# A change to a kernel

A Trainium2 kernel in Tile for eight cores. Each change is traced through the code before it is run; then its result is given, and at the end why.

## The inputs

From the reference program:

~~~python
D_MODEL = 1024
BATCH = 1
SEQ = 512
DEPTH = 1
HEAD_DIM = 64
NSA_HEADS = 8
NSA_KV_GROUPS = 2
NSA_HPG = NSA_HEADS // NSA_KV_GROUPS
CMP_BLOCK = 32
CMP_STRIDE = 16
CMP_HIDDEN = 256
SEL_BLOCK = 64
SEL_TOPK = 16
NSA_WINDOW = 512
Q_BLOCK = 128
FORCE_SCORE = 1e6
DIL_GROUPS = ((128, 1), (512, 4), (2048, 16))
DIL_HPG = 4
DIL_HEADS = DIL_HPG * len(DIL_GROUPS)
DIL_BLOCK = 128
D_FF = -(-8 * D_MODEL // (3 * 256)) * 256
NSA_Q = NSA_HEADS * HEAD_DIM
NSA_KV = 3 * 2 * NSA_KV_GROUPS * HEAD_DIM
NSA_GATE = NSA_HEADS * 3
DIL_QKV = 3 * DIL_HEADS * HEAD_DIM
MERGE_GATE = 2 * D_MODEL
IN_SPLITS = tuple(int(c) for c in np.cumsum([NSA_Q, NSA_KV, NSA_GATE, DIL_QKV]))
D_IN = NSA_Q + NSA_KV + NSA_GATE + DIL_QKV + MERGE_GATE
NSA_OUT = NSA_HEADS * HEAD_DIM
DIL_OUT = DIL_HPG * HEAD_DIM
N_ALIBI = NSA_HEADS + DIL_HEADS
EPS = 1e-6
NEG_INF = -1e30
TINY = 1e-30
kernel_name = "hybrid_nsa_dilated_alibi_trunk"
_drawn_inputs = setup_float32
def setup_float32(seed: int = 0) -> dict:
    key = jax.random.key(0)
    ks = jax.random.split(key, 16)
    def nrm(k, shape, fan):
        return jax.random.normal(k, shape, jnp.float32) * (fan ** -0.5)
    def gain(k, shape):
        return 1.0 + 0.01 * jax.random.normal(k, shape, jnp.float32)
    return {
        "x": jax.random.normal(ks[0], (BATCH, SEQ, D_MODEL), jnp.float32),
        "norm_mix": gain(ks[1], (DEPTH, D_MODEL)),
        "w_in": nrm(ks[2], (DEPTH, D_MODEL, D_IN), D_MODEL),
        "pe_k": 0.1 * jax.random.normal(ks[3], (DEPTH, CMP_BLOCK, HEAD_DIM), jnp.float32),
        "pe_v": 0.1 * jax.random.normal(ks[4], (DEPTH, CMP_BLOCK, HEAD_DIM), jnp.float32),
        "w_ck1": nrm(ks[5], (DEPTH, CMP_BLOCK * HEAD_DIM, CMP_HIDDEN), CMP_BLOCK * HEAD_DIM),
        "w_ck2": nrm(ks[6], (DEPTH, CMP_HIDDEN, HEAD_DIM), CMP_HIDDEN),
        "w_cv1": nrm(ks[7], (DEPTH, CMP_BLOCK * HEAD_DIM, CMP_HIDDEN), CMP_BLOCK * HEAD_DIM),
        "w_cv2": nrm(ks[8], (DEPTH, CMP_HIDDEN, HEAD_DIM), CMP_HIDDEN),
        "w_up_nsa": nrm(ks[9], (DEPTH, NSA_OUT, D_MODEL), NSA_OUT),
        "w_up_dil": nrm(ks[10], (DEPTH, DIL_OUT, D_MODEL), DIL_OUT),
        "w_out": nrm(ks[11], (DEPTH, D_MODEL, D_MODEL), D_MODEL),
        "norm_ffn": gain(ks[12], (DEPTH, D_MODEL)),
        "w_ffn_in": nrm(ks[13], (DEPTH, D_MODEL, 2 * D_FF), D_MODEL),
        "w_ffn_out": nrm(ks[14], (DEPTH, D_FF, D_MODEL), D_FF),
        "norm_final": gain(ks[15], (D_MODEL,)),
    }
def setup_float32(seed=0):
    import zlib
    import numpy as np
    out = dict(_drawn_inputs(seed))
    spreads = {}
    factors = {'norm_mix': 8.0, 'pe_k': 8.0, 'pe_v': 10.514, 'norm_ffn': 33.077, 'norm_final': 32.717}
    for name, (base, spread) in spreads.items():
        noise = np.random.default_rng([zlib.crc32(name.encode()), seed]).standard_normal(out[name].shape)
        drawn = base * np.exp(spread * noise) if base else spread * noise
        out[name] = __import__('jax').numpy.asarray(drawn.astype(out[name].dtype))
    for name, factor in factors.items():
        out[name] = (out[name] * factor).astype(out[name].dtype)
    return out
def setup_inputs():
    return {k: jnp.asarray(v).astype(jnp.bfloat16) for k, v in setup_float32(0).items()}
~~~

## The kernel

This version passes the check below. Parts that the changes do not touch are left out, as marked.

~~~python
import contextlib
import numpy as np
import ml_dtypes
from concourse import mybir
import concourse.bass as bass
from concourse.libnrt import PhysicalAddress, get_dma_mask_from_physical, logical_to_physical_core_id
from concourse.kernels.custom_comms.operand import DstId, remote_transfer
BF = mybir.dt.bfloat16
F16 = mybir.dt.float16
F32 = mybir.dt.float32
ALU = mybir.AluOpType
ACTF = mybir.ActivationFunctionType
AX = mybir.AxisListType
NEG = -1e30
NULL = -1e29
GROUPS = [list(range(8))]
Q, K0, KC, Q0, Q1, Q2, K1, K2, KS, KW = 0, 512, 1024, 1056, 1312, 1568, 1824, 2080, 2336, 2848
QKW, AUGW = 2336, 3360
def input_shard_spec():
    return {}
def _hilo(v):
    hi = v.astype(np.float16)
    lo = (v - hi.astype(np.float64)).astype(np.float16)
    return hi, lo
# ... lines 25 to 30 left out
    def qa(c, off, slope, tt):
        hi, lo = _hilo(-slope * tt)
        aug[c, 0, off:off + len(tt)] = 1
        aug[c, 1, off:off + len(tt)] = 1
        aug[c, 2, off:off + len(tt)] = hi
        aug[c, 3, off:off + len(tt)] = lo
    def ka(c, off, slope, tt):
        hi, lo = _hilo(slope * tt)
        aug[c, 0, off:off + len(tt)] = hi
        aug[c, 1, off:off + len(tt)] = lo
        aug[c, 2, off:off + len(tt)] = 1
        aug[c, 3, off:off + len(tt)] = 1
# ... lines 43 to 72 left out
    same = ((p[:, None] % 32) == (p[None, :] % 32)).astype(np.float32)
# ... lines 74 to 79 left out
def _p2p(tc, cc, sem, plan):
    for arm in tc.SwitchCoreId([mybir.EngineType.Pool], n=256):
        base = arm.logical - arm.logical % 8
        items = plan(arm.logical % 8)
        per = 16 // len(items)
        taken, sends = 0, []
        for d, dst, src in items:
            pd = logical_to_physical_core_id(base + d, arm.node_id_4, trn_type="TRN2")
            free = get_dma_mask_from_physical(arm.pa.phys, pd) & ~taken
            mask = sum(1 << e for e in [e for e in range(16) if free >> e & 1][:per])
            taken |= mask
            pa = PhysicalAddress.from_phys(pd, node_id=arm.node_id_4)
            sends.append(remote_transfer(dst_ids=[DstId(rid=pa.rid, pnc=pa.pnc)], dma_engine_mask=mask,
                                         remote_sem=sem.sem, src=src, dst=dst))
        cc.remote_dma_fused(sends)
# ... lines 95 to 108 left out
def kernel(tc, ins, outs):
    with tc.manual_schedule():
        _body(tc, ins, outs)
def _body(tc, ins, outs):
# ... lines 113 to 116 left out
    w_in = ins["w_in"][0]
    V, A, P, T, SY = nc.vector, nc.scalar, nc.gpsimd, nc.tensor, nc.sync
    with tc.sbuf_pool(name="sb", bufs=1) as sb, tc.psum_pool(name="ps", bufs=7) as pp:
        cnt = [0]
        def bank(shape, dt=F32):
            cnt[0] += 1
            return pp.tile(shape, dt, name=f"bk{cnt[0]}", tag="bk", bufs=7)
        def st(shape, dt, name, tag=None):
            return sb.tile(shape, dt, name=name, tag=tag or name)
        def mm(o, l, r, s, e):
            T.matmul(o, l, r, start=s, stop=e, skip_group_check=True)
        issued = []
        def ld(dst, src, win=None):
            d = SY.dma_start(out=dst, in_=src)
            issued.append(d.ins)
            if win:
                tc.add_manual_dep(d.ins, issued[-1 - win].name,
                                  mybir.DependencyInfo(mybir.DependencyClass.Sync, mybir.DependencyReason.DATA),
                                  reason="bounded prefetch")
# ... lines 136 to 139 left out
        ld(idb[:], id_t[:])
        ld(gl[0:8, :], ins["norm_mix"][0].rearrange("(k p) -> k p", p=128))
        ld(gl[8:16, :], ins["norm_ffn"][0].rearrange("(k p) -> k p", p=128))
        for a in range(1, 4):
            ld(xt[:, a, :], ins["x"][0, a * 128:(a + 1) * 128, :])
        pid = SY.partition_id()
        mem = pid % 4
        hoff = (pid // 2) * 64
        goff = 512 + (pid // 4) * 64
        dlv = w_in[:, 1304:3608].rearrange("(k p) (b c) -> p k b c", p=128, c=256)
        def ldw(dst, off, n, win=None):
            ld(dst, w_in[:, bass.ds(off, n)].rearrange("(k p) c -> p k c", p=128), win)
        wA = st([128, 8, 128], BF, "wA")
        wV = st([128, 8, 99], BF, "wV")
        wD = st([128, 8, 6, 64], BF, "wD")
        wD2 = st([128, 8, 2, 64], BF, "wD2")
        wM = st([128, 8, 256], BF, "wM")
        ldw(wA[:, :, 0:64], goff + (mem + mem // 3) * 128, 64)
        ldw(wA[:, :, 64:128], pid * 64, 64)
        ldw(wV[:, :, 0:32], goff + 384 + (mem // 2) * 256 + (mem % 2) * 32, 32)
        ld(wV[:, :, 32:96], dlv[:, :, 6, bass.ds(hoff, 64)])
        ldw(wV[:, :, 96:99], 1280 + pid * 3, 3)
        pel = st([8, 128], BF, "pel")
        ld(pel[:, 0:64], ins["pe_k"][0, bass.ds(mem * 8, 8), :])
        ld(pel[:, 64:128], ins["pe_v"][0, bass.ds(mem * 8, 8), :])
        for b, jj in enumerate((0, 1, 2, 4, 3, 5)):
            ld(wD[:, :, b, :], dlv[:, :, jj, bass.ds(hoff, 64)], 7 if b < 3 else 6)
        QK = st([68, QKW], F16, "QK")
        KG = st([68, 2, 512], F16, "KG")
        ld(QK[64:68, :], aug_t[bass.ds(pid * 4, 4), 0:QKW])
        ld(KG[64:68, :, :], aug_t[bass.ds(pid * 4, 4), QKW:AUGW].rearrange("p (b c) -> p b c", b=2))
        for b in range(2):
            ld(wD2[:, :, b, :], dlv[:, :, 7 + b, bass.ds(hoff, 64)], 5)
        mk = st([128, 384 + 640], BF, "mk")
        ld(mk[:, 384:], masks_t[:])
        wide, dmask, triT, tri4T = mk[:, 0:512], mk[:, 384:640], mk[:, 640:768], mk[:, 768:896]
        ident, nident, cmN = idb[:, 0:128], idb[:, 128:256], mk[:, 896:1024]
        wc = st([128, 8, 256], BF, "wc")
        for i, nm in enumerate(("w_ck1", "w_cv1")):
            ld(wc[i * 64:(i + 1) * 64, :, :],
               ins[nm][0][bass.ds(mem * 512, 512), :].rearrange("(l d) c -> d l c", d=64))
        wc2 = st([128, 2, 2, 64], BF, "wc2")
        for i, nm in enumerate(("w_ck2", "w_cv2")):
            ld(wc2[:, i, :, :], ins[nm][0].rearrange("(k p) c -> p k c", p=128))
        dmt = st([128, 642], BF, "dmt")
        ld(dmt[:], dm_t[bass.ds((pid % 2) * 128, 128), :])
        ldw(wM[:], 3608 + pid * 256, 256)
        ptab = st([128, 160], F32, "ptab")
        ld(ptab[:], pair_t[:])
        pairm, tokm = ptab[:, 0:128], ptab[:, 128:160]
        xo = st([128, 2, 256], BF, "xo")
        xov = ins["x"][0, bass.ds(pid * 64, 64), :].rearrange("(h t) (q n) -> q t h n", h=2, q=4)
        W = 4
        wup = st([128, 8, 1024], BF, "wup")
        for q in range(4):
            ld(wup[0:64, 2 * q:2 * q + 2, :], ins["w_up_nsa"][0][q * 128:(q + 1) * 128, :].rearrange("(r p) c -> p r c", p=64), W)
        for q in range(2):
            ld(wup[64:128, 2 * q:2 * q + 2, :], ins["w_up_dil"][0][q * 128:(q + 1) * 128, :].rearrange("(r p) c -> p r c", p=64), W)
        tiles = (0, 2, 4, 6, 1, 3, 5, 7)
        wo = st([128, 8, 1024], BF, "wo")
        for j in tiles[:6]:
            ld(wo[:, j, :], ins["w_out"][0][j * 128:(j + 1) * 128, :], W)
        for q in range(4):
            ld(xo[q * 32:(q + 1) * 32, :, :], xov[q])
        wg = st([128, 8, 2, 352], BF, "wg")
        fv = ins["w_ffn_in"][0].rearrange("(k p) (b c) -> p k b c", p=128, c=2816)
        wf = st([128, 3, 1024], BF, "wf")
        g3 = st([128, 256], BF, "g3")
        def after(inst):
            tc.add_manual_dep(issued[-1], inst.name,
                              mybir.DependencyInfo(mybir.DependencyClass.Sync, mybir.DependencyReason.DATA),
                              reason="exchange first")
        def load_wo(inst):
            for j in tiles[6:]:
                ld(wo[:, j, :], ins["w_out"][0][j * 128:(j + 1) * 128, :])
                after(inst)
        wg_pieces = [(q, b) for q in range(2) for b in range(2)]
        def load_wg(inst, pieces):
            for q, b in pieces:
                ld(wg[:, q * 4:q * 4 + 4, b, :], fv[:, q * 4:q * 4 + 4, b, bass.ds(pid * 352, 352)])
                after(inst)
        def load_wf(inst):
            for kt, n in enumerate((128, 128, 96)):
                ld(wf[0:n, kt, :], ins["w_ffn_out"][0][bass.ds(pid * 352 + kt * 128, n), :])
                after(inst)
            for q in range(4):
                ld(g3[q * 32:(q + 1) * 32, :], ins["norm_final"][q * 256:(q + 1) * 256].unsqueeze(0).to_broadcast([32, 256]))
        warm = st([1, 2], F32, "warm")
        V.memset(warm[:], 0.0)
# ... lines 229 to 241 left out
        V.memset(vD0[:, :, 64:65], 1.0)
        vD1 = st([128, 2, 2, 65], BF, "vD1")
        V.memset(vD1[:, :, :, 64:65], 1.0)
        vca = st([32, 65], BF, "vca")
# ... lines 246 to 248 left out
        CC = st([128, 544], F16, "CC")
# ... lines 250 to 252 left out
        pwarm = pp.tile([128, 384], F32, name="pwarm", tag="warm", bufs=1)
        def keep_busy(n):
            for _ in range(n):
                mm(pwarm[:], ones[:], mk[:, 0:384], True, True)
        keep_busy(6)
        VR = st([128, 4, 128], BF, "VR")
        hrecv = st([128, 4, 128], F16, "hrecv")
        yT = st([128, 8, 64], BF, "yT")
# ... lines 261 to 281 left out
        hT = [st([128, 8, 128], F16, f"hT{a}") for a in range(4)]
        hO = st([128, 8, 2, 128], F16, "hO")
# ... lines 284 to 288 left out
        def norm(a):
            V.tensor_scalar(xs[:, a, :], xt[:, a, :], rr[:, a:a + 1], None, ALU.mult)
            pts[a] = [bank([128, 4, 128], F16) for _ in range(2)]
            for k in range(8):
                T.transpose(pts[a][k // 4][:, k % 4, :], xs[:, a, k * 128:(k + 1) * 128], id16[:])
        def evac(a, h):
            ks = slice(4 * h, 4 * h + 4)
            V.tensor_tensor(hT[a][:, ks, :], pts[a][h][:], gT[:, ks].unsqueeze(2).to_broadcast([128, 4, 128]), ALU.mult)
        def evac_act(a, h):
            for k in range(4 * h, 4 * h + 4):
                A.mul(hT[a][:, k, :], pts[a][h][:, k % 4, :], gT[:, k:k + 1])
        def ownc(a):
            src = hT[a][:].rearrange("p k (j r h) -> p h k r j", r=2, h=2)[:, bass.ds(par, 1), :, :, :]
            P.tensor_copy(hO[:, :, :, a * 32:(a + 1) * 32], src.rearrange("p a k r j -> p (a k) r j"))
        def proj_qk(a):
            for k in range(8):
                mm(pA[:, a * 128:(a + 1) * 128], wA[:, k, :], hT[a][:, k, :], k == 0, k == 7)
        def proj_v(a):
            for k in range(8):
                mm(pV[:, a, :], hT[a][:, k, :], wV[:, k, :], k == 0, k == 7)
# ... lines 309 to 345 left out
        def kdst(i):
            return (CC[0:64, 0:512], CC[64:128, 0:512], KG[0:64, 0, :], KG[0:64, 1, :])[i]
# ... lines 348 to 354 left out
        PT = st([128, 2, 1280], BF, "PT")
        ms = [st([128, 1280], F32, f"ms{b}") for b in range(2)]
        PR = [st([128, 1280], BF, f"PR{b}") for b in range(2)]
        nm = st([128, 2, 4], F32, "nm")
        blk = lambda a: 64 * a * (a + 1)
        def scores(br, a):
            n = 128 * (a + 1)
            ps = bank([128, 512])
            mm(ps[:, 0:n], QK[:, Q + a * 128:Q + (a + 1) * 128], KG[:, br - 1, 0:n], True, True)
            return ps
        def row_max(br, a, ps):
            n = 128 * (a + 1)
            V.tensor_tensor_reduce(out=ms[br - 1][:, blk(a):blk(a) + n], in0=ps[:, 0:n], in1=wide[:, 384 - 128 * a:512],
                                   scale=1.0, scalar=-3e38, op0=ALU.add, op1=ALU.max, accum_out=mx[:, br, a:a + 1])
        def neg(br, a):
            V.tensor_scalar(nm[:, br - 1, a:a + 1], mx[:, br, a:a + 1], -1.0, None, ALU.mult)
        def row_maxes(br, pss):
            for a in range(4):
                row_max(br, a, pss[a])
                if a:
                    neg(br, a - 1)
            neg(br, 3)
        def exps(br, tiles):
            for a in tiles:
                c = slice(blk(a), blk(a + 1))
                A.activation(PR[br - 1][:, c], ms[br - 1][:, c], ACTF.Exp, bias=nm[:, br - 1, a:a + 1])
        def flips(br, tiles):
            ps = bank([128, 1024], BF)
            c0 = blk(tiles[0])
            n = blk(tiles[-1] + 1) - c0
            for b in range(n // 128):
                T.transpose(ps[:, b * 128:(b + 1) * 128], PR[br - 1][:, c0 + b * 128:c0 + (b + 1) * 128], ident)
            return c0, n, ps
        def flipped(br, f, eng):
            c0, n, ps = f
            dst = PT[:, br - 1, c0:c0 + n]
            if eng is A:
                A.copy(dst, ps[:, 0:n])
            else:
                eng.tensor_copy(dst, ps[:, 0:n])
        def pvs(br):
            po = bank([128, 4, 65])
            for a in range(4):
                for kb in range(a + 1):
                    c = blk(a) + kb * 128
                    mm(po[:, a, :], PT[:, br - 1, c:c + 128], vN[:, kb, br - 1, :], kb == 0, kb == a)
            return po
        ppe = bank([128, 8], BF)
        T.transpose(ppe[:], pel[:], ident[0:8, 0:8])
        peT = st([128, 8], F16, "peT")
        A.copy(peT[:], ppe[:])
        pDq = [bank([128, 256]) for _ in range(2)]
        pDk = [bank([128, 512]) for _ in range(2)]
        for m0 in range(2):
            for k in range(8):
                mm(pDq[m0][:], wD[:, k, 2 * m0:2 * m0 + 2, :], hO[:, k, :, :], k == 0, k == 7)
        def k0_mm(a, k, b, c0, first, last):
            mm(pDk[b][b * 64:b * 64 + 64, c0:c0 + 128], wD[:, k, 4, :], hT[a][:, k, :], first, last)
        for k in range(8):
            mm(pDk[0][0:64, 0:256], wD[:, k, 5, :], hO[:, k, :, :], k == 0, k == 7)
            k0_mm(0, k, 1, 0, k == 0, k == 7)
            k0_mm(1, k, 1, 128, False, k == 7)
        sc1 = [scores(1, a) for a in range(4)]
        for k in range(8):
            k0_mm(2, k, 1, 256, False, k == 7)
            k0_mm(3, k, 0, 256, k == 0, k == 7)
        rho = lambda o: QK[0:64, o:o + 256]
        A.mul(rho(Q0), pDq[0][0:64, :], 0.125)
        A.mul(rho(Q1), pDq[0][64:128, :], 0.125)
        V.tensor_scalar(rho(Q2), pDq[1][0:64, :], 0.125, None, ALU.mult)
        V.tensor_copy(rho(K1), pDq[1][64:128, :])
        CO = st([128, 8, 32], F16, "CO")
        V.tensor_tensor(CO[:], CC[:, bass.ds(vl0, 512)].rearrange("p (n l) -> p l n", l=16)[:, 0:8, :],
                        peT[:].unsqueeze(2).to_broadcast([128, 8, 32]), ALU.add)
        row_maxes(1, sc1)
        A.copy(QK[0:64, K0:K0 + 384], pDk[1][64:128, 0:384])
        exps(1, (0, 1))
        V.tensor_copy(QK[0:64, K0 + 384:K0 + 512], pDk[0][0:64, 256:384])
        V.tensor_copy(rho(K2), pDk[0][0:64, 0:256])
        pv1 = bank([128, 2, 128])
        for r in range(2):
            for k in range(8):
                mm(pv1[:, r, :], hO[:, k, r, :], wD2[:, k, :, :], k == 0, k == 7)
        A.copy(vD1[:, :, :, 0:64], pv1[:].rearrange("p r (b c) -> p r b c", b=2))
        P.tensor_scalar(ga[:], gz[:], 0.5, 0.5, ALU.mult, ALU.add)
        P.tensor_copy(vN[:, :, :, 0:64].rearrange("p a b (h c) -> p b h a c", h=2),
                      VR[:].rearrange("p (b h) (a c) -> p b h a c", b=2, a=4))
        gsend = [st([128, 8, 64], F16, f"gsend{b}") for b in range(2)]
        ig = []
        def gate_mm(b, h, part=(0, 1), ps=None):
            ps = ps or bank([128, 256])
            for a in part:
                for k in range(8):
                    mm(ps[:, a * 128:(a + 1) * 128], wM[:, k, b * 128:(b + 1) * 128], hT[2 * h + a][:, k, :], k == 0, k == 7)
            return ps
        def gate_out(b, h, ps):
            d = A.activation(gsend[b][:, 4 * h:4 * h + 4, :], ps.rearrange("p (s f) -> p s f", s=4), ACTF.Tanh, scale=0.5)
            if h and b:
                gate_send(1)
            return d
        def gate_send(b):
            ig.append(cc.remote_dma_broadcast_einops(grecv[b], gsend[b][:], remote_sem=rg[b], rearrange="R p S f -> S p R f"))
        md = st([128, 2, 2], F32, "md")
        mdm = st([128, 2], F32, "mdm")
        dgd = st([128, 2, 128], BF, "dgd")
        def dil_max(r, part):
            if part == 0:
                V.tensor_tensor_reduce(out=junk[:, 0:512], in0=dil_s[r][0][:], in1=dmt[:, 2 - 2 * r:514 - 2 * r], scale=1.0,
                                       scalar=-3e38, op0=ALU.add, op1=ALU.max, accum_out=md[:, r, 0:1])
            else:
                V.tensor_tensor_reduce(out=junk[:, 512:768], in0=dil_s[r][1][:], in1=dmask, scale=1.0, scalar=-3e38,
                                       op0=ALU.add, op1=ALU.max, accum_out=md[:, r, 1:2])
        def dil_all(r):
            V.tensor_tensor(mdm[:, r:r + 1], md[:, r, 0:1], md[:, r, 1:2], ALU.max)
        ph = [bank([128, 2, 32]) for _ in range(2)]
        for l in range(8):
            for hf in range(2):
                for i in range(2):
                    r = slice(i * 64, (i + 1) * 64)
                    first = l == 0 and hf == 0
                    w1 = wc[r, l, hf * 128:(hf + 1) * 128]
                    mm(ph[i][:, hf, :], w1, CO[r, l, :], first, l == 7)
        hsend = st([128, 2, 2, 32], F16, "hsend")
        sc2 = [scores(2, a) for a in range(4)]
        exps(1, (2,))
        A.copy(hsend[:, 0, :, :], ph[0][:])
        A.copy(hsend[:, 1, :, :], ph[1][:])
        row_maxes(2, sc2)
        exps(1, (3,))
        exps(2, (0, 1, 2))
        _p2p(tc, cc, rh, lambda me: [(me // 4 * 4 + j, hrecv[:, me % 4, :], hsend[:].rearrange("p b f n -> p (b f n)"))
                                     for j in range(4)])
        cc.wait_inc(rh, 16, acquire=[hrecv[:]])
        phb = bank([128, 256])
        phs = phb[:, 0:128]
        gp = bank([128, 256])
        f1 = [flips(1, (0, 1, 2)), flips(1, (3,))]
        def dil_mm(r):
            pa, pb = bank([128, 512]), bank([128, 256])
            q = lambda o: QK[:, o + r * 128:o + (r + 1) * 128]
            mm(pa[:], q(Q0), QK[:, K0:K0 + 512], True, True)
            mm(pb[:, 0:128], q(Q1), q(K1), True, True)
            mm(pb[:, 128:256], q(Q2), q(K2), True, True)
            return pa, pb
        dil_s = [dil_mm(0)]
        flipped(1, f1[1], V)
        gate_mm(0, 0, (0,), gp)
        for j in range(4):
            mm(phs, id16[:], hrecv[:, j, :], j == 0, j == 3)
        hz = st([128, 128], F32, "hz")
        hs = st([128, 160], F16, "hs")
        P.memset(hs[:, 128:], 0.0)
        A.activation(hz[:], phs, ACTF.Tanh, scale=0.5)
        exps(2, (3,))
        V.scalar_tensor_tensor(hs[:, 0:128], hz[:], 1.0, phs, ALU.add, ALU.mult)
        dil_s.append(dil_mm(1))
        gate_mm(0, 0, (1,), gp)
        pk, pv = phb[0:64, 128:159], phb[0:64, 160:224]
        for hf in range(2):
            mm(pk, wc2[:, 0, hf, :], hs[:, hf * 32:hf * 32 + 31], hf == 0, hf == 1)
        for hf in range(2):
            mm(pv, hs[:, (2 + hf) * 32:(2 + hf) * 32 + 64], wc2[:, 1, hf, :], hf == 0, hf == 1)
        A.mul(QK[0:64, KC:KC + 31], pk, 0.5)
        A.mul(vca[0:31, 0:64], pv[0:31, :], 0.5)
        gate_mm(0, 1, (0,), pwarm)
        ps = bank([128, 4, 32])
        for a in range(4):
            mm(ps[:, a, :], QK[:, Q + a * 128:Q + (a + 1) * 128], QK[:, KC:KC + 32], True, True)
        f2 = [flips(2, (0, 1, 2)), flips(2, (3,))]
        flipped(1, f1[0], A)
        flipped(2, f2[0], A)
        flipped(2, f2[1], A)
        ysrc = st([128, 512], BF, "ysrc")
        P.memset(ysrc[64:128, :], 0.0)
        cf = st([128, 3, 4], F32, "cf")
        yt = st([128, 3, 4, 64], F32, "yt")
        yb = st([128, 4, 64], BF, "yb")
        def scaled(br, po, a0, a1):
            V.tensor_tensor(yt[:, br, a0:a1, :], po[:, a0:a1, 0:64],
                            cf[:, br, a0:a1].unsqueeze(2).to_broadcast([128, a1 - a0, 64]), ALU.mult)
        sc = st([128, 4, 32], F32, "sc")
        PCt = st([128, 4, 32], BF, "PCt")
        dil_max(0, 0)
        dil_max(0, 1)
        dil_max(1, 0)
        dil_all(0)
        V.tensor_tensor(sc[:], ps[:], cmN.rearrange("p (a n) -> p a n", a=4), ALU.add)
        dil_max(1, 1)
        V.tensor_reduce(mx[:, 0, :], sc[:], op=ALU.max, axis=AX.X)
        dil_all(1)
        V.tensor_tensor(sc[:], sc[:], mx[:, 0, :].unsqueeze(2).to_broadcast([128, 4, 32]), ALU.subtract)
        for r in range(2):
            V.tensor_scalar(dgd[:, r, :], nident, mdm[:, r:r + 1], None, ALU.mult)
        A.activation(PCt[:], sc[:], ACTF.Exp)
        gate_out(0, 0, gp[:])
        p1 = pvs(1)
        lD = st([128, 2], F32, "lD")
        yd = st([128, 2, 64], BF, "yd")
        r_ = lambda br, po: V.reciprocal(cf[:, br, :], po[:, :, 64])
        c_ = lambda br: V.scalar_tensor_tensor(cf[:, br, :], cf[:, br, :], 1e30, ga[:, :, br], ALU.min, ALU.mult)
        r_(1, p1)
        pa = bank([128, 4, 2, 64])
        pb = bank([128, 2, 2, 128])
        PD = st([128, 1024], BF, "PD")
        mm(pa[:], ident, dmt[:, 514:642].unsqueeze(1).to_broadcast([128, 4, 128]), True, False)
        width = (64, 64, 64, 32)
        for b in range(4):
            mm(pa[:, b, :, 0:width[b]], QK[:, K0 + b * 128:K0 + (b + 1) * 128],
               QK[:, Q0:Q0 + 256].rearrange("p (r j) -> p r j", r=2)[:, :, 32 * b:32 * b + width[b]], False, False)
        mm(pb[:, 0, :, :], ident, triT.unsqueeze(1).to_broadcast([128, 2, 128]), True, False)
        mm(pb[:, 1, :, :], ident, tri4T.unsqueeze(1).to_broadcast([128, 2, 128]), False, False)
        for g, (qo, ko) in enumerate(((Q1, K1), (Q2, K2))):
            for r in range(2):
                mm(pb[:, g, r, :], QK[:, ko + r * 128:ko + (r + 1) * 128], QK[:, qo + r * 128:qo + (r + 1) * 128], False, False)
        pct = bank([32, 512], BF)
        for a in range(4):
            T.transpose(pct[:, a * 128:(a + 1) * 128], PCt[:, a, :], ident)
        PC = st([32, 512], BF, "PC")
        A.copy(PC[:], pct[:])
        p2 = pvs(2)
        for b in range(4):
            mm(pa[:, b, :, 0:width[b]], ones[:], dgd[:, :, 32 * b:32 * b + width[b]], False, True)
        for g in range(2):
            mm(pb[:, g, :, :], ones[:], dgd[:], False, True)
        A.activation(PD[:, 0:512], pa[:].rearrange("p b r j -> p (b r j)"), ACTF.Exp)
        A.activation(PD[:, 512:1024], pb[:].rearrange("p b r j -> p (b r j)"), ACTF.Exp)
        r_(2, p2)
        c_(1)
        c_(2)
        scaled(1, p1, 0, 4)
        scaled(2, p2, 0, 4)
        P.tensor_tensor(out=yt[:, 1, :, :], in0=yt[:, 1, :, :], in1=yt[:, 2, :, :], op=ALU.add)
        poc = bank([128, 4, 65])
        for a in range(4):
            mm(poc[:, a, :], PC[:, a * 128:(a + 1) * 128], vca[:], True, True)
        gate_mm(0, 1, (1,), pwarm)
        gate_out(0, 1, pwarm[:, 0:256])
        gp1 = bank([128, 256])
        po = bank([128, 2, 65])
        for r in range(2):
            for g in range(2):
                c0 = 512 + g * 256 + r * 128
                mm(po[:, r, :], PD[:, c0:c0 + 128], vD1[:, r, g, :], g == 0 and r == 0, False)
        for b in range(4):
            for r in range(2):
                for e in range(2 if b < 3 else 1):
                    c0 = b * 128 + r * 64 + e * 32
                    T.matmul(po[32 * (b + e):32 * (b + e) + 32, r, :], PD[:, c0:c0 + 32], vD0[:, b, :], start=False,
                             stop=b == 3, skip_group_check=True, tile_position=(0, 32 * (b + e)))
        r_(0, poc)
        c_(0)
        for h_ in range(2):
            scaled(0, poc, 2 * h_, 2 * h_ + 2)
        add = lambda h_: V.tensor_tensor(yb[:, 2 * h_:2 * h_ + 2, :], yt[:, 0, 2 * h_:2 * h_ + 2, :], yt[:, 1, 2 * h_:2 * h_ + 2, :], ALU.add)
        add(0)
        V.tensor_scalar(lD[:], po[:, :, 64], 1e-30, None, ALU.max)
        add(1)
        V.reciprocal(lD[:], lD[:])
        V.tensor_tensor(yd[:], po[:, :, 0:64], lD[:].unsqueeze(2).to_broadcast([128, 2, 64]), ALU.mult)
        gate_mm(1, 0, (0,), gp1)
        pyt = [bank([64, 256], BF) for _ in range(2)]
        for a in range(4):
            T.transpose(pyt[a // 2][:, (a % 2) * 128:(a % 2 + 1) * 128], yb[:, a, :], ident)
        pyd = bank([64, 2, 128], BF)
        for r in range(2):
            T.transpose(pyd[:, r, :], yd[:, r, :], ident)
        A.copy(ysrc[0:64, 0:256], pyt[0][:])
        V.tensor_copy(ysrc[0:64, 256:512], pyt[1][:])
        d = V.tensor_copy(ysrc[64:128, :].rearrange("p (s x) -> p s x", s=8)[:, :, 0:32].rearrange("p s (r j) -> p r s j", r=2),
                          pyd[:].rearrange("p r (s j) -> p r s j", s=8))
        load_wo(d.ins)
        i1 = cc.remote_dma_broadcast_einops(yT[:], ysrc[:].rearrange("p (s f) -> p s f", s=8),
                                            remote_sem=ry, rearrange="R p S f -> S p R f")
        gate_send(0)
        gate_mm(1, 0, (1,), gp1)
        gate_out(1, 0, gp1[:])
        d = gate_out(1, 1, gate_mm(1, 1)[:])
        load_wg(d.ins, wg_pieces[:2])
        cc.wait_inc(ry, i1, acquire=[yT[:]])
        for b in range(2):
            cc.wait_inc(rg[b], ig[b], acquire=[grecv[b]])
        yD = yT[64:128, :, 0:32].rearrange("p (a h) (r j) -> p a j r h", h=2, r=2)
        m1 = st([128, 8, 64], BF, "m1")
        m2 = st([128, 8, 64], BF, "m2")
        mg = st([128, 8, 64], BF, "mg")
        uab = []
        def merge(jq, n, c):
            js, t = slice(jq * 2, jq * 2 + n), slice(c * 32, c * 32 + 32)
            u = slice(jq % 2 * 2, jq % 2 * 2 + n)
            ua, ub = uab[jq // 2]
            g = lambda br: gall[:, jq // 2, 4 * br + jq % 2 * 2:4 * br + jq % 2 * 2 + n, t]
            V.scalar_tensor_tensor(m1[:, js, t], g(0), 1.0, ua[:, u, t], ALU.add, ALU.mult)
            V.scalar_tensor_tensor(m2[:, js, t], g(1), 1.0, ub[:, u, t], ALU.add, ALU.mult)
            V.tensor_tensor(mg[:, js, t], m1[:, js, t], m2[:, js, t], ALU.add)
        for jq in range(4):
            if jq % 2 == 0:
                uab.append((bank([128, 4, 64]), bank([128, 4, 64])))
            ua, ub = uab[jq // 2]
            for j in range(2):
                t_ = tiles[jq * 2 + j]
                js = slice(t_ * 128, (t_ + 1) * 128)
                u = jq % 2 * 2 + j
                for r in range(8):
                    mm(ua[:, u, :], wup[0:64, r, js], yT[0:64, r, :], r == 0, r == 7)
                    if r % 2:
                        mm(ub[:, u, :], wup[64:128, r // 2, js], yD[:, r // 2, :, :, :], r == 1, r == 7)
            merge(jq, 2, 0)
        x2b = st([128, 2, 256], BF, "x2b")
        x2l = st([128, 2, 256], BF, "x2l")
        x2 = st([128, 2, 256], F32, "x2")
        h2p = [st([128, 2, 128], BF, f"h2p{c}") for c in range(2)]
        s2 = st([128, 2], F32, "s2")
        r2 = st([128, 2], F32, "r2")
        dss = st([128, 2, 32], F32, "dss")
        r2s = st([128, 2, 32], F32, "r2s")
        px = [bank([128, 256]), bank([128, 256])]
        def quarters(o, l, rhs, s_, e_):
            for q in range(4):
                T.matmul(o[q * 32:(q + 1) * 32, :], l, rhs[:, q * 256:(q + 1) * 256], start=s_, stop=e_,
                         skip_group_check=True, tile_position=(0, q * 32))
        def out_mm(c, js):
            for j in js:
                quarters(px[c], mg[:, j, c * 32:(c + 1) * 32], wo[:, tiles[j], :], j == 0, j == 7)
        def resid(c):
            V.scalar_tensor_tensor(x2b[:, c, :], px[c][:], 0.5, xo[:, c, :], ALU.mult, ALU.add)
            A.activation(junk2[:, 0:256], x2b[:, c, :], ACTF.Square, accum_out=s2[:, c:c + 1])
        def flip(c):
            ph2 = bank([128, 2, 4, 32], BF)
            for k in range(2):
                T.transpose(ph2[:, k, :, :], x2b[:, c, k * 128:(k + 1) * 128], ident)
            gk = gT[:, 8:16].rearrange("p (q k) -> p k q", k=2).unsqueeze(3).to_broadcast([128, 2, 4, 32])
            hv = h2p[c][:].rearrange("p k (q t) -> p k q t", q=4)
            if c:
                V.tensor_tensor(hv, ph2[:], gk, ALU.mult)
            else:
                for k in range(2):
                    d = V.tensor_tensor(hv[:, k, :, :], ph2[:, k, :, :], gk[:, k, :, :], ALU.mult)
                load_wg(d.ins, wg_pieces[2:])
        def scales(c):
            V.tensor_scalar(dss[:, c, :], tokm, r2[:, c:c + 1], None, ALU.mult)
            pr = bank([128, 32])
            mm(pr[:], onesf[:], dss[:, c, :], True, True)
            return V.tensor_copy(r2s[:, c, :], pr[:])
# ... lines 698 to 700 left out
        def xscale(c):
            m_ = rms[:, c:c + 1]
            V.reciprocal(m_, r2[:, c:c + 1])
            V.scalar_tensor_tensor(x2[:, c, :], px[c][:], 0.5, xo[:, c, :], ALU.mult, ALU.add)
            V.scalar_tensor_tensor(epsv[:, c:c + 1], m_, 1e-6, m_, ALU.mult, ALU.mult)
            V.tensor_scalar(zb[:, c, :], x2[:, c, :], m_, None, ALU.mult)
            V.scalar_tensor_tensor(x2l[:, c, :], x2[:, c, :], m_, zb[:, c, :], ALU.mult, ALU.subtract)
        merge(0, 4, 1)
        out_mm(0, range(8))
        resid(0)
        out_mm(1, range(4))
        merge(2, 4, 1)
        flip(0)
        out_mm(1, range(4, 8))
        resid(1)
        aT = [st([128, 3, 256], BF, f"aT{c}") for c in range(2)]
        wx = st([128, 8, 192], BF, "wx")
        tok = lambda c, k: hA[2 * c + k % 2][:].rearrange("p r (q t) -> p q r t", q=4)[:, k // 2, :, :]
        def ffn_part(c, m_, ps, ks, first, last):
            for b in range(2):
                for k in ks:
                    mm(ps[:, b, :], wg[:, k, b, m_ * 128:(m_ + 1) * 128], tok(c, k), first and b == 0 and k == ks[0],
                       last and k == ks[-1])
        def ffn_mm(c, m_):
            ps = bank([128, 2, 256])
            for b in range(2):
                for k in range(8):
                    mm(ps[:, b, :], wg[:, k, b, m_ * 128:(m_ + 1) * 128], tok(c, k), k == 0, k == 7)
            return ps
        bc = lambda dst, src, q: cc.remote_dma_broadcast_einops(dst, src, remote_sem=q, repeat="R p f -> S p R f")
        ih = [bc(hA[k][:], h2p[0][:, k, :], qs[k]) for k in range(2)]
        pr = [bank([128, 1]) for _ in range(2)]
        mm(pr[0][:], pairm, s2[:, 0:1], True, True)
        V.tensor_scalar(r2[:, 0:1], pr[0][:], 1e-6, None, ALU.add)
        P.tensor_tensor(out=r2[:, 0:1], in0=r2[:, 0:1], in1=mhalf[:], op=ALU.pow)
        keep_busy(2)
# ... lines 737 to 740 left out
        scales(0)
        V.tensor_scalar(r2[:, 1:2], pr[1][:], 1e-6, None, ALU.add)
        i2 = bc(rA[0][:], r2s[:, 0, :], qs[4])
        P.tensor_tensor(out=r2[:, 1:2], in0=r2[:, 1:2], in1=mhalf[:], op=ALU.pow)
# ... lines 745 to 772 left out
        def evac(c, m_, ps):
            g = gu[c][m_][:, 0, :]
            V.tensor_tensor(g, ps[:, 0, :], rv[c], ALU.mult)
            A.activation(g, g, ACTF.Silu)
            V.tensor_tensor(aT[c][:, m_, :], g, ps[:, 1, :], ALU.mult)
# ... lines 778 to 805 left out
        sizes = (128, 128, 96)
        def acc(o, c, d, ms, cw, c0, nd):
            for m_ in ms:
                n = sizes[m_]
                l = aT[c][0:n, m_, d * 32:d * 32 + 32]
                for q in range(4):
                    T.matmul(o[q * 32:(q + 1) * 32, :], l, wf[0:n, m_, q * 256 + c0:q * 256 + c0 + cw],
                             start=m_ == 0 and d % nd == 0, stop=m_ == 2, skip_group_check=True, tile_position=(0, q * 32))
        def to_send(dst, src, eng):
            if eng is A:
                A.copy(dst, src)
            else:
                V.tensor_copy(dst, src)
        def ffn_out0():
            pss = [bank([128, 2, 256]) for _ in range(4)]
            first = lambda dp: [acc(pss[dp][:, e, :], 0, dp * 2 + e, (0, 1), 256, 0, 2) for e in range(2)]
            first(0)
            first(1)
            for dp in range(4):
                if dp < 2:
                    first(dp + 2)
                for e in range(2):
                    acc(pss[dp][:, e, :], 0, dp * 2 + e, (2,), 256, 0, 2)
                to_send(fs[0][:, dp * 2:dp * 2 + 2, :], pss[dp][:], (V, A)[dp % 2])
# ... lines 830 to 848 left out
            def squares(c):
                A.activation(junk2[:, 0:256], ps3[c][:], ACTF.Square, accum_out=s3[:, c:c + 1])
                V.tensor_tensor(x3[:, c, :], ps3[c][:], g3[:], ALU.mult)
            def scale(c):
                pr = bank([128, 1])
                mm(pr[:], pairm, s3[:, c:c + 1], True, True)
                r = r3[:, c:c + 1]
                A.activation(r, pr[:], ACTF.Sqrt, bias=epsv[:, c:c + 1])
                V.reciprocal(r, r)
                V.tensor_scalar(yo[:, c, :], x3[:, c, :], r, None, ALU.mult)
            def deliver(c):
                _gather0(tc, cc, qs[3 + c], lambda me: (ya[c][:, me, :], yo[:, c, :]), ya[c][:])
                for q in range(4):
                    eng = A if c and q % 2 else SY
                    eng.dma_start(out=outv[c][q], in_=ya[c][q * 32:(q + 1) * 32, :, :])
            def total(c, frs, h=None):
                o = ps3[c][:] if h is None else ps3[c][:, cols[h]:cols[h + 1]]
                for r in range(8):
                    mm(o, ident, frs[:, r, :], False, r == 7)
# ... lines 868 to 894 left out
~~~

## The check

Each version is built for the chip and then run in the instruction-level simulator with its race detector on. The run must end, and the outputs must be finite and agree with the reference within bounds. A version can fail by a data race, a semaphore race, a deadlock, NaN or inf, wrong values, a read of memory that it has not written, or a refusal by the build. The simulator fills memory that was never written with NaN and refuses most reads of bytes that still belong to an earlier tile. Tile gives a tile its slot at its first write; tiles of one tag take their slots in the order in which the code first writes them, while other ready work may be reordered; a deadlock over slots is found when the kernel is built.

## Change 1, to the kernel above

~~~diff
--- before.py
+++ after.py
@@ -168,8 +168,6 @@
         KG = st([68, 2, 512], F16, "KG")
         ld(QK[64:68, :], aug_t[bass.ds(pid * 4, 4), 0:QKW])
         ld(KG[64:68, :, :], aug_t[bass.ds(pid * 4, 4), QKW:AUGW].rearrange("p (b c) -> p b c", b=2))
-        for b in range(2):
-            ld(wD2[:, :, b, :], dlv[:, :, 7 + b, bass.ds(hoff, 64)], 5)
         mk = st([128, 384 + 640], BF, "mk")
         ld(mk[:, 384:], masks_t[:])
         wide, dmask, triT, tri4T = mk[:, 0:512], mk[:, 384:640], mk[:, 640:768], mk[:, 768:896]
@@ -181,9 +179,12 @@
         wc2 = st([128, 2, 2, 64], BF, "wc2")
         for i, nm in enumerate(("w_ck2", "w_cv2")):
             ld(wc2[:, i, :, :], ins[nm][0].rearrange("(k p) c -> p k c", p=128))
+        for b in range(2):
+            ld(wD2[:, :, b, :], dlv[:, :, 7 + b, bass.ds(hoff, 64)])
         dmt = st([128, 642], BF, "dmt")
         ld(dmt[:], dm_t[bass.ds((pid % 2) * 128, 128), :])
-        ldw(wM[:], 3608 + pid * 256, 256)
+        for q in range(2):
+            ld(wM[:, 4 * q:4 * q + 4, :], w_in[q * 512:(q + 1) * 512, bass.ds(3608 + pid * 256, 256)].rearrange("(k p) c -> p k c", p=128), 3)
         ptab = st([128, 160], F32, "ptab")
         ld(ptab[:], pair_t[:])
         pairm, tokm = ptab[:, 0:128], ptab[:, 128:160]
@@ -197,7 +198,7 @@
             ld(wup[64:128, 2 * q:2 * q + 2, :], ins["w_up_dil"][0][q * 128:(q + 1) * 128, :].rearrange("(r p) c -> p r c", p=64), W)
         tiles = (0, 2, 4, 6, 1, 3, 5, 7)
         wo = st([128, 8, 1024], BF, "wo")
-        for j in tiles[:6]:
+        for j in tiles[:5]:
             ld(wo[:, j, :], ins["w_out"][0][j * 128:(j + 1) * 128, :], W)
         for q in range(4):
             ld(xo[q * 32:(q + 1) * 32, :, :], xov[q])
@@ -210,7 +211,7 @@
                               mybir.DependencyInfo(mybir.DependencyClass.Sync, mybir.DependencyReason.DATA),
                               reason="exchange first")
         def load_wo(inst):
-            for j in tiles[6:]:
+            for j in tiles[5:]:
                 ld(wo[:, j, :], ins["w_out"][0][j * 128:(j + 1) * 128, :])
                 after(inst)
         wg_pieces = [(q, b) for q in range(2) for b in range(2)]
@@ -405,11 +406,13 @@
         A.copy(peT[:], ppe[:])
         pDq = [bank([128, 256]) for _ in range(2)]
         pDk = [bank([128, 512]) for _ in range(2)]
+        pD3 = bank([64, 128])
         for m0 in range(2):
             for k in range(8):
                 mm(pDq[m0][:], wD[:, k, 2 * m0:2 * m0 + 2, :], hO[:, k, :, :], k == 0, k == 7)
         def k0_mm(a, k, b, c0, first, last):
-            mm(pDk[b][b * 64:b * 64 + 64, c0:c0 + 128], wD[:, k, 4, :], hT[a][:, k, :], first, last)
+            o = pDk[1][64:128, c0:c0 + 128] if b else pD3[:]
+            mm(o, wD[:, k, 4, :], hT[a][:, k, :], first, last)
         for k in range(8):
             mm(pDk[0][0:64, 0:256], wD[:, k, 5, :], hO[:, k, :, :], k == 0, k == 7)
             k0_mm(0, k, 1, 0, k == 0, k == 7)
@@ -417,7 +420,7 @@
         sc1 = [scores(1, a) for a in range(4)]
         for k in range(8):
             k0_mm(2, k, 1, 256, False, k == 7)
-            k0_mm(3, k, 0, 256, k == 0, k == 7)
+            k0_mm(3, k, 0, 0, k == 0, k == 7)
         rho = lambda o: QK[0:64, o:o + 256]
         A.mul(rho(Q0), pDq[0][0:64, :], 0.125)
         A.mul(rho(Q1), pDq[0][64:128, :], 0.125)
@@ -426,16 +429,9 @@
         CO = st([128, 8, 32], F16, "CO")
         V.tensor_tensor(CO[:], CC[:, bass.ds(vl0, 512)].rearrange("p (n l) -> p l n", l=16)[:, 0:8, :],
                         peT[:].unsqueeze(2).to_broadcast([128, 8, 32]), ALU.add)
+        V.tensor_copy(rho(K2), pDk[0][0:64, 0:256])
         row_maxes(1, sc1)
-        A.copy(QK[0:64, K0:K0 + 384], pDk[1][64:128, 0:384])
-        exps(1, (0, 1))
-        V.tensor_copy(QK[0:64, K0 + 384:K0 + 512], pDk[0][0:64, 256:384])
-        V.tensor_copy(rho(K2), pDk[0][0:64, 0:256])
-        pv1 = bank([128, 2, 128])
-        for r in range(2):
-            for k in range(8):
-                mm(pv1[:, r, :], hO[:, k, r, :], wD2[:, k, :, :], k == 0, k == 7)
-        A.copy(vD1[:, :, :, 0:64], pv1[:].rearrange("p r (b c) -> p r b c", b=2))
+        exps(1, (0, 1, 2))
         P.tensor_scalar(ga[:], gz[:], 0.5, 0.5, ALU.mult, ALU.add)
         P.tensor_copy(vN[:, :, :, 0:64].rearrange("p a b (h c) -> p b h a c", h=2),
                       VR[:].rearrange("p (b h) (a c) -> p b h a c", b=2, a=4))
@@ -466,28 +462,26 @@
                                        op0=ALU.add, op1=ALU.max, accum_out=md[:, r, 1:2])
         def dil_all(r):
             V.tensor_tensor(mdm[:, r:r + 1], md[:, r, 0:1], md[:, r, 1:2], ALU.max)
-        ph = [bank([128, 2, 32]) for _ in range(2)]
+        pht = bank([128, 2, 2, 32])
+        ph = [pht[:, i, :, :] for i in range(2)]
         for l in range(8):
             for hf in range(2):
                 for i in range(2):
                     r = slice(i * 64, (i + 1) * 64)
                     first = l == 0 and hf == 0
                     w1 = wc[r, l, hf * 128:(hf + 1) * 128]
-                    mm(ph[i][:, hf, :], w1, CO[r, l, :], first, l == 7)
+                    mm(ph[i][:, hf, :], w1, CO[r, l, :], first and i == 0, l == 7)
         hsend = st([128, 2, 2, 32], F16, "hsend")
+        A.copy(hsend[:], pht[:])
         sc2 = [scores(2, a) for a in range(4)]
-        exps(1, (2,))
-        A.copy(hsend[:, 0, :, :], ph[0][:])
-        A.copy(hsend[:, 1, :, :], ph[1][:])
+        exps(1, (3,))
+        A.copy(QK[0:64, K0:K0 + 384], pDk[1][64:128, 0:384])
+        A.copy(QK[0:64, K0 + 384:K0 + 512], pD3[:])
         row_maxes(2, sc2)
-        exps(1, (3,))
         exps(2, (0, 1, 2))
         _p2p(tc, cc, rh, lambda me: [(me // 4 * 4 + j, hrecv[:, me % 4, :], hsend[:].rearrange("p b f n -> p (b f n)"))
                                      for j in range(4)])
         cc.wait_inc(rh, 16, acquire=[hrecv[:]])
-        phb = bank([128, 256])
-        phs = phb[:, 0:128]
-        gp = bank([128, 256])
         f1 = [flips(1, (0, 1, 2)), flips(1, (3,))]
         def dil_mm(r):
             pa, pb = bank([128, 512]), bank([128, 256])
@@ -498,7 +492,13 @@
             return pa, pb
         dil_s = [dil_mm(0)]
         flipped(1, f1[1], V)
-        gate_mm(0, 0, (0,), gp)
+        dil_max(0, 0)
+        pv1 = bank([128, 2, 128])
+        for r in range(2):
+            for k in range(8):
+                mm(pv1[:, r, :], hO[:, k, r, :], wD2[:, k, :, :], k == 0, k == 7)
+        phb = bank([128, 256])
+        phs = phb[:, 0:128]
         for j in range(4):
             mm(phs, id16[:], hrecv[:, j, :], j == 0, j == 3)
         hz = st([128, 128], F32, "hz")
@@ -507,8 +507,11 @@
         A.activation(hz[:], phs, ACTF.Tanh, scale=0.5)
         exps(2, (3,))
         V.scalar_tensor_tensor(hs[:, 0:128], hz[:], 1.0, phs, ALU.add, ALU.mult)
+        dil_max(0, 1)
+        A.copy(vD1[:, :, :, 0:64], pv1[:].rearrange("p r (b c) -> p r b c", b=2))
         dil_s.append(dil_mm(1))
-        gate_mm(0, 0, (1,), gp)
+        gp = bank([128, 256])
+        gate_mm(0, 0, (0,), gp)
         pk, pv = phb[0:64, 128:159], phb[0:64, 160:224]
         for hf in range(2):
             mm(pk, wc2[:, 0, hf, :], hs[:, hf * 32:hf * 32 + 31], hf == 0, hf == 1)
@@ -516,26 +519,23 @@
             mm(pv, hs[:, (2 + hf) * 32:(2 + hf) * 32 + 64], wc2[:, 1, hf, :], hf == 0, hf == 1)
         A.mul(QK[0:64, KC:KC + 31], pk, 0.5)
         A.mul(vca[0:31, 0:64], pv[0:31, :], 0.5)
-        gate_mm(0, 1, (0,), pwarm)
+        gate_mm(0, 0, (1,), gp)
         ps = bank([128, 4, 32])
         for a in range(4):
             mm(ps[:, a, :], QK[:, Q + a * 128:Q + (a + 1) * 128], QK[:, KC:KC + 32], True, True)
+        flipped(1, f1[0], A)
         f2 = [flips(2, (0, 1, 2)), flips(2, (3,))]
-        flipped(1, f1[0], A)
         flipped(2, f2[0], A)
         flipped(2, f2[1], A)
         ysrc = st([128, 512], BF, "ysrc")
         P.memset(ysrc[64:128, :], 0.0)
         cf = st([128, 3, 4], F32, "cf")
-        yt = st([128, 3, 4, 64], F32, "yt")
-        yb = st([128, 4, 64], BF, "yb")
+        yt = st([128, 3, 4, 64], BF, "yt")
         def scaled(br, po, a0, a1):
             V.tensor_tensor(yt[:, br, a0:a1, :], po[:, a0:a1, 0:64],
                             cf[:, br, a0:a1].unsqueeze(2).to_broadcast([128, a1 - a0, 64]), ALU.mult)
         sc = st([128, 4, 32], F32, "sc")
         PCt = st([128, 4, 32], BF, "PCt")
-        dil_max(0, 0)
-        dil_max(0, 1)
         dil_max(1, 0)
         dil_all(0)
         V.tensor_tensor(sc[:], ps[:], cmN.rearrange("p (a n) -> p a n", a=4), ALU.add)
@@ -571,6 +571,7 @@
             T.transpose(pct[:, a * 128:(a + 1) * 128], PCt[:, a, :], ident)
         PC = st([32, 512], BF, "PC")
         A.copy(PC[:], pct[:])
+        gate_mm(0, 1, (0,), pwarm)
         p2 = pvs(2)
         for b in range(4):
             mm(pa[:, b, :, 0:width[b]], ones[:], dgd[:, :, 32 * b:32 * b + width[b]], False, True)
@@ -583,13 +584,17 @@
         c_(2)
         scaled(1, p1, 0, 4)
         scaled(2, p2, 0, 4)
-        P.tensor_tensor(out=yt[:, 1, :, :], in0=yt[:, 1, :, :], in1=yt[:, 2, :, :], op=ALU.add)
         poc = bank([128, 4, 65])
         for a in range(4):
             mm(poc[:, a, :], PC[:, a * 128:(a + 1) * 128], vca[:], True, True)
         gate_mm(0, 1, (1,), pwarm)
         gate_out(0, 1, pwarm[:, 0:256])
-        gp1 = bank([128, 256])
+        pyt = [bank([64, 2, 128]) for _ in range(2)]
+        def token_last(br, a):
+            mm(pyt[a // 2][:, a % 2, :], yt[:, br, a, :], ident, br == 1 and a % 2 == 0, br == 0)
+        for br in (1, 2):
+            for a in range(4):
+                token_last(br, a)
         po = bank([128, 2, 65])
         for r in range(2):
             for g in range(2):
@@ -605,29 +610,23 @@
         c_(0)
         for h_ in range(2):
             scaled(0, poc, 2 * h_, 2 * h_ + 2)
-        add = lambda h_: V.tensor_tensor(yb[:, 2 * h_:2 * h_ + 2, :], yt[:, 0, 2 * h_:2 * h_ + 2, :], yt[:, 1, 2 * h_:2 * h_ + 2, :], ALU.add)
-        add(0)
         V.tensor_scalar(lD[:], po[:, :, 64], 1e-30, None, ALU.max)
-        add(1)
         V.reciprocal(lD[:], lD[:])
         V.tensor_tensor(yd[:], po[:, :, 0:64], lD[:].unsqueeze(2).to_broadcast([128, 2, 64]), ALU.mult)
-        gate_mm(1, 0, (0,), gp1)
-        pyt = [bank([64, 256], BF) for _ in range(2)]
         for a in range(4):
-            T.transpose(pyt[a // 2][:, (a % 2) * 128:(a % 2 + 1) * 128], yb[:, a, :], ident)
+            token_last(0, a)
         pyd = bank([64, 2, 128], BF)
         for r in range(2):
             T.transpose(pyd[:, r, :], yd[:, r, :], ident)
-        A.copy(ysrc[0:64, 0:256], pyt[0][:])
-        V.tensor_copy(ysrc[0:64, 256:512], pyt[1][:])
+        A.copy(ysrc[0:64, 0:256], pyt[0][:].rearrange("p a t -> p (a t)"))
+        A.copy(ysrc[0:64, 256:512], pyt[1][:].rearrange("p a t -> p (a t)"))
         d = V.tensor_copy(ysrc[64:128, :].rearrange("p (s x) -> p s x", s=8)[:, :, 0:32].rearrange("p s (r j) -> p r s j", r=2),
                           pyd[:].rearrange("p r (s j) -> p r s j", s=8))
         load_wo(d.ins)
         i1 = cc.remote_dma_broadcast_einops(yT[:], ysrc[:].rearrange("p (s f) -> p s f", s=8),
                                             remote_sem=ry, rearrange="R p S f -> S p R f")
         gate_send(0)
-        gate_mm(1, 0, (1,), gp1)
-        gate_out(1, 0, gp1[:])
+        gate_out(1, 0, gate_mm(1, 0)[:])
         d = gate_out(1, 1, gate_mm(1, 1)[:])
         load_wg(d.ins, wg_pieces[:2])
         cc.wait_inc(ry, i1, acquire=[yT[:]])
@@ -640,25 +639,24 @@
         uab = []
         def merge(jq, n, c):
             js, t = slice(jq * 2, jq * 2 + n), slice(c * 32, c * 32 + 32)
-            u = slice(jq % 2 * 2, jq % 2 * 2 + n)
-            ua, ub = uab[jq // 2]
+            ua, ub = uab[jq]
             g = lambda br: gall[:, jq // 2, 4 * br + jq % 2 * 2:4 * br + jq % 2 * 2 + n, t]
-            V.scalar_tensor_tensor(m1[:, js, t], g(0), 1.0, ua[:, u, t], ALU.add, ALU.mult)
-            V.scalar_tensor_tensor(m2[:, js, t], g(1), 1.0, ub[:, u, t], ALU.add, ALU.mult)
+            V.scalar_tensor_tensor(m1[:, js, t], g(0), 1.0, ua[:, :, t], ALU.add, ALU.mult)
+            V.scalar_tensor_tensor(m2[:, js, t], g(1), 1.0, ub[:, :, t], ALU.add, ALU.mult)
             V.tensor_tensor(mg[:, js, t], m1[:, js, t], m2[:, js, t], ALU.add)
         for jq in range(4):
-            if jq % 2 == 0:
-                uab.append((bank([128, 4, 64]), bank([128, 4, 64])))
-            ua, ub = uab[jq // 2]
+            uab.append((bank([128, 2, 64]), bank([128, 2, 64])))
+            ua, ub = uab[jq]
             for j in range(2):
                 t_ = tiles[jq * 2 + j]
                 js = slice(t_ * 128, (t_ + 1) * 128)
-                u = jq % 2 * 2 + j
                 for r in range(8):
-                    mm(ua[:, u, :], wup[0:64, r, js], yT[0:64, r, :], r == 0, r == 7)
+                    mm(ua[:, j, :], wup[0:64, r, js], yT[0:64, r, :], r == 0, r == 7)
                     if r % 2:
-                        mm(ub[:, u, :], wup[64:128, r // 2, js], yD[:, r // 2, :, :, :], r == 1, r == 7)
+                        mm(ub[:, j, :], wup[64:128, r // 2, js], yD[:, r // 2, :, :, :], r == 1, r == 7)
             merge(jq, 2, 0)
+            if jq in (1, 2):
+                merge(jq - 1, 2, 1)
         x2b = st([128, 2, 256], BF, "x2b")
         x2l = st([128, 2, 256], BF, "x2l")
         x2 = st([128, 2, 256], F32, "x2")
@@ -705,11 +703,11 @@
             V.scalar_tensor_tensor(epsv[:, c:c + 1], m_, 1e-6, m_, ALU.mult, ALU.mult)
             V.tensor_scalar(zb[:, c, :], x2[:, c, :], m_, None, ALU.mult)
             V.scalar_tensor_tensor(x2l[:, c, :], x2[:, c, :], m_, zb[:, c, :], ALU.mult, ALU.subtract)
-        merge(0, 4, 1)
+        merge(2, 2, 1)
         out_mm(0, range(8))
         resid(0)
+        merge(3, 2, 1)
         out_mm(1, range(4))
-        merge(2, 4, 1)
         flip(0)
         out_mm(1, range(4, 8))
         resid(1)
~~~

### Trace

1. Hunks in order.
   - wD2 loads move later, with no window.
   - wM loads in two halves, window 3.
   - wo: five tiles early and three in `load_wo`.
   - New bank `pD3` takes the fourth K0 tile.
   - The `rho(K2)` copy moves up. The K0 copies move down, onto A.
   - pv1 moves after `dil_mm(0)`.
   - Two `ph` banks become one, `pht`, with one start flag and one copy to hsend.
   - `dil_max(0, *)` moves earlier; gp and the first pwarm gate half move later.
   - yt becomes BF; yb and the Pool add go. pyt becomes F32 [64,2,128], accumulated by `token_last`. gp1 goes.
   - uab: four pairs of [128,2,64] instead of two of [128,4,64]. Merges for c=1 run per jq.

2. Loads. `wM[:, 4 * q:4 * q + 4, :]` takes rows 0..511 and then 512..1023, with k = 4 each, so all 8 k are covered. In `load_wo`, `tiles[5:]` is 3, 5, 7 and `tiles[:5]` is 0, 2, 4, 6, 1, so all eight wo tiles are written. Window 3 indexes `issued[-4]`, which exists by then. wD2 is written before pv1 reads it. Closed.

3. Slots through sc1. First writes run ppe, q0, q1, k0, k1, s0, s1 (seven). s2 takes ppe's slot after the peT copy. s3 needs pDq[0], freed by the two A.mul. pD3 then needs one more, freed by `rho(Q2)` and `rho(K1)` on V. None of these readers depends on s3 or pD3. pht needs another slot: `V.tensor_copy(rho(K2), pDk[0][0:64, 0:256])` frees pDk[0] before row_maxes. No cycle.

4. sc2 needs four slots while k1, s0..s3, D3 and pht hold seven. row_maxes(1) on V frees s0..s3 and depends only on sc1. A's line is exps(1,(0,1,2)), the hsend copy, exps(1,(3,)), then the two K0 copies; none needs sc2. Closed.

5. Slots around `dil_mm(1)`. Does f1[0] staying live block PE? Its reader `flipped(1, f1[0], A)` follows the pk and pv reads, which follow PE's `dil_mm(1)`. At pb1 the tiles that may still be live are f1a, pv1, phb, pa1 and pb1, because V's flipped, `dil_max(0, 0)` and `dil_max(0, 1)` free f1b, pa0 and pb0. With gp that is six. The older code held f1a, gp, phb, pa0, pb0, pa1 and pb1, which is seven at this place, so any freed slot may be taken rather than the oldest. ps follows; phb is freed by `A.mul(vca...)`, then f1a, pa1, pb1, gp, ps, f2a and f2b make seven. Fits.

6. Names and data. `dil_max(0, 0)` needs dil_s[0], dmt and md, all defined above it. K0's copies come before `dil_mm(0)`; sc2 reads only Q and KG. The vD1 copy comes before po uses vD1. pD3 is written only at [64,128] and read whole. All have writers.

7. pht. The writes are `mm(ph[i][:, hf, :], w1, CO[r, l, :], first and i == 0, l == 7)`. Written bits: l=0, hf=0, i=0 starts and clears the whole bank on four quadrants. Then (hf0,i1), (hf1,i0) and (hf1,i1) find clear bits and overwrite 32 columns each; l=1..7 add. As arithmetic in issue order this is right, and the hsend layout (b, f, n) matches i, hf, n.

8. The same lines, on operand position. `r = slice(i * 64, (i + 1) * 64)`: i=0 contracts over partitions 0..63, i=1 over partitions 64..127. These are two row tiles of 64 rows, M=128 columns. Before, i=0 wrote ph[0] and i=1 wrote ph[1], each in its own bank. Now both write pht: 2·2·32 fp32 = 512 bytes, one bank, all four quadrants. The innermost loop alternates i, so l=0 issues rows 0..63 to columns 0..31, then at once rows 64..127 to columns 64..95 of that bank; l=4 and l=7 do the same.

   Does queue order on TensorE close it? The Trainium skill's PSUM page says different row tiles cannot access one bank at the same time, and that two TensorE writes from different row tiles of one tiling mode into one bank × quadrant raise PSUM_COLLISION, measured at four or more fp32 columns per matmul. Here each has 32. The tensor engine page says matmuls on distinct row groups run concurrently, starting about 4 ns apart. Disjoint columns do not help, since the conflict is by bank and quadrant. Between two TensorE instructions Tile gives queue order only, and no semaphore or other engine's instruction stands between the pair. Nothing orders these writes. This is a bank conflict.

9. Is this arrangement already present elsewhere? The merge matmuls use rows 0..63 into ua and rows 64..127 into ub, which are separate banks before and after the change. poc's K=32 matmuls all start at row 0. pk, pv and phs use K=128. So no printed line shows the shared-bank form to be harmless.

10. token_last. lhsT is yt [128,64] BF, rhs is ident [128,128] BF, out is [64,128] F32. Start is set for br=1, a=0 in pyt[0] and a=2 in pyt[1]; a=1 and a=3 overwrite on clear bits; br=2 and br=0 add. K=128, one row tile. yt in bf16 rounds three terms instead of the sum, a small error. `c_` caps the reciprocal at 1e30, so a zero numerator gives 0 and the identity product brings no NaN from there.

11. Slots late: p1, p2, pa, pb, poc, pyt0 and pyt1 are seven. po needs one release; scaled(1) frees p1 and the PD activations free pa and pb. V's order (r_(2), c_, scaled(1), scaled(2), r_(0)) needs no po first. No cycle.

12. uab. merge(0,2,1) runs after jq=1 and frees pair 0. merge(1,2,1) after jq=2 frees pair 1. Pair 3 then fits beside pair 2, with px after them. Gate columns `4*br + jq%2*2` with n=2 match ua's two. `out_mm(1, range(4))` needs c=1 of jq 0 and 1, both done; range(4, 8) needs merge(2,2,1) and merge(3,2,1), both on V ahead of flip(0). Closed.

13. Weighing. Slots, names, flags and shapes hold. The one fault found is pht: 32 alternating matmuls from row tiles 0 and 64 into one bank with nothing between them. It does not depend on schedule choices. The remaining doubt is whether the detector judges concurrent row tiles; if it does not, the values come out right in issue order. The forecast is a PSUM bank conflict, reported as a data race at the compression matmuls.

Verdict before the run: it fails with a data race (chance of passing: 36 in 100).

### Result

The version failed with a data race.

~~~text
concourse.bass_interp.WorkerRaceCondition: Worker process crashed during simulation: 3 (exit code 1), 4 (exit code 1), 5 (exit code 1), 8 (exit code 1)
Worker 3 raised bass_rust.PsumBankConflict: PSUM bank conflict (core 2): PE WRITE(bk22_1019) and the earlier PE WRITE(bk22_1019) both use PSUM bank 7, partitions 0-31, and nothing orders them: the earlier instruction is PE instruction #348 and engine PE is only synchronized with PE instructions through #302. PSUM collision: two Tensor Engine matmuls from different row tiles (stationary operands at SBUF partitions 0 and 64, tiling mode 64x128) write the same PSUM bank quadrant (partitions 0-127 and 0-127) without ordering. The PE array runs different row tiles of one tiling mode concurrently; o [cut]
Prior Instruction I-1020 :  PE Matmult wait:S[DVE_88]>=31 out=[dt.float32@bk22_1019_set:[[128, 128], [1, 32]]] in=[dt.float16@CO_998_set:[[256, 64], [1, 32]], dt.bfloat16@wc_139_set:[[2048, 64], [1, 128]]] start_tensor_calc=True stop_tensor_calc=False tile_size=(64, 128) tile_position=(0, 0) ldweights=False  layer=timed_kernel
Current Instruction I-1021 :  PE Matmult out=[dt.float32@bk22_1019_set+64:[[128, 128], [1, 32]]] in=[dt.float16@CO_998_set+16384:[[256, 64], [1, 32]], dt.bfloat16@wc_139_set+131072:[[2048, 64], [1, 128]]] start_tensor_calc=False stop_tensor_calc=False tile_size=(64, 128) tile_position=(64, 0) ldweights=False  layer=timed_kernel
Prior Instruction Traceback:
File "kernel.py", line 111, in kernel
_body(tc, ins, outs)
File "kernel.py", line 473, in _body
mm(ph[i][:, hf, :], w1, CO[r, l, :], first and i == 0, l == 7)
File "kernel.py", line 127, in mm
T.matmul(o, l, r, start=s, stop=e, skip_group_check=True)
~~~

## Trying a fix

Step 8 found this fault: I-1020 and I-1021 write bk22_1019, the tile `pht`, from tile positions (0, 0) and (64, 0) in bank 7, unordered. Here each row tile gets its own bank and start flag; sequencing the halves within one bank would, without a wait or an explicit drain, still leave a boundary with queue order only.

~~~diff
--- before.py
+++ after.py
@@ -463,6 +463,5 @@
         def dil_all(r):
             V.tensor_tensor(mdm[:, r:r + 1], md[:, r, 0:1], md[:, r, 1:2], ALU.max)
-        pht = bank([128, 2, 2, 32])
-        ph = [pht[:, i, :, :] for i in range(2)]
+        ph = [bank([128, 2, 32]) for _ in range(2)]
         for l in range(8):
             for hf in range(2):
@@ -471,7 +470,8 @@
                     first = l == 0 and hf == 0
                     w1 = wc[r, l, hf * 128:(hf + 1) * 128]
-                    mm(ph[i][:, hf, :], w1, CO[r, l, :], first and i == 0, l == 7)
+                    mm(ph[i][:, hf, :], w1, CO[r, l, :], first, l == 7)
         hsend = st([128, 2, 2, 32], F16, "hsend")
-        A.copy(hsend[:], pht[:])
+        A.copy(hsend[:, 0, :, :], ph[0][:])
+        A.copy(hsend[:, 1, :, :], ph[1][:])
         sc2 = [scores(2, a) for a in range(4)]
         exps(1, (3,))
~~~

Rows 0..63 write only ph[0] and rows 64..127 only ph[1], each with its own start. The risk is one more slot: ph[0] takes the one freed by `rho(K2)`, ph[1] one freed by `row_max(1, 0)`. Both hsend copies stay before sc2, so k1 and pD3 leave five slots for its four tiles, and no cycle arises. A second fault hidden in the moved work is the remaining doubt. Chance of passing: 88 in 100.

The patched version passed the check.

The pass confirms that separate banks with separate start flags clear the conflict, and that the extra slot causes no deadlock; the patched version was not run on a chip. The patch cures the fault. It gives up the shared `pht` bank and its single hsend copy, and keeps the rest of the change. No printed line shows another place to mend. No run tested any one of the other hunks alone.

## Why change 1 failed

The rule that decides the case is on the Trainium skill's PSUM page: two matmuls from different row tiles may not write one bank quadrant at the same time, and keeping them apart is left to software. Before the change the two `ph` banks protected these lines. A chip would be harmed: that page measures PSUM_COLLISION for such pairs at four or more fp32 columns, and these have 32.

The trace in hindsight. The forecast was right, and step 8 decided it. Step 7 also holds: the flags are right as arithmetic in issue order, which does not order the two row tiles.

The counts of step 5 hold: five tiles at pb1 and six with gp, once V has freed f1b, pa0 and pb0, and seven in the older code, once V's copy has freed f1b.

The result settles step 13's doubt whether the detector judges concurrent row tiles: it does. The slot steps meet no deadlock, since the failing version was built and reached the simulator, and the patched version passed with one slot more. Steps 3 and 6 lean on left-out lines: the readers of banks allocated before `ppe`, and the definition of `junk` that `dil_max` writes, are not printed.

To carry over. When a change merges accumulators into one PSUM bank, check the SBUF start partitions of the matmuls that write it: operands at partitions 0 and 64 are different row tiles, and disjoint columns of a bank quadrant do not keep them apart.
